# A change to a kernel

A Trainium2 kernel in Tile. Each change is traced through the code before it is run; then its result is given, and at the end why.

## The inputs

From the reference program:

~~~python
D_MODEL = 2048
BATCH = 1
SEQ = 512
DEPTH = 1
CTX_LEN = 256
GRID_W = 64
D_MIX = D_MODEL
W_CONV = D_MIX // 2
W_LRU = D_MIX - W_CONV
N_CONV_GROUPS = 16
N_LRU_HEADS = 16
LRU_HEAD_DIM = W_LRU // N_LRU_HEADS
CONV_A_WIDTH = 3
CONV_A_LEFT = 1
CONV_B_WIDTH = 4
CONV_B_LEFT = 2
LRU_C = 8.0
N_DIR = 2
D_IN_PROJ = 4 * W_CONV + 2 * W_LRU
EPS = 1e-6
kernel_name = "hybrid_conv_rglru_parallel_heads_dit"
_drawn_inputs = setup_inputs
def setup_inputs(seed: int = 0) -> dict:
    key = jax.random.key(seed)
    ks = jax.random.split(key, 20)
    f = jnp.float32
    nrm = lambda k, s, sc: jax.random.normal(k, s, f) * sc
    a0 = jax.random.uniform(ks[17], (DEPTH, N_DIR, W_LRU), f, 0.9, 0.999)
    s = a0 ** (1.0 / LRU_C)
    lru_lambda = jnp.log(s) - jnp.log1p(-s)
    return {
        "x": nrm(ks[0], (BATCH, SEQ, D_MODEL), 1.0),
        "c": nrm(ks[1], (BATCH, D_MODEL), 1.0),
        "ctx": nrm(ks[2], (BATCH, CTX_LEN, D_MODEL), 1.0),
        "c_ctx": nrm(ks[3], (D_MODEL,), 1.0),
        "norm_g": 1.0 + nrm(ks[4], (DEPTH, D_MODEL), 0.02),
        "w_ada": nrm(ks[5], (DEPTH, D_MODEL, 3 * D_MODEL), 0.5 * D_MODEL ** -0.5),
        "b_ada": nrm(ks[6], (DEPTH, 3 * D_MODEL), 0.02),
        "w_in": nrm(ks[7], (DEPTH, D_MODEL, D_IN_PROJ), D_MODEL ** -0.5),
        "w_conv_a": nrm(ks[8], (DEPTH, CONV_A_WIDTH, W_CONV), CONV_A_WIDTH ** -0.5),
        "w_conv_b": nrm(ks[9], (DEPTH, CONV_B_WIDTH, W_LRU), CONV_B_WIDTH ** -0.5),
        "b_conv_b": nrm(ks[10], (DEPTH, W_LRU), 0.02),
        "lru_wa": nrm(ks[11], (DEPTH, N_DIR, N_LRU_HEADS, LRU_HEAD_DIM, LRU_HEAD_DIM), LRU_HEAD_DIM ** -0.5),
        "lru_ba": nrm(ks[12], (DEPTH, N_DIR, W_LRU), 0.02),
        "lru_wx": nrm(ks[13], (DEPTH, N_DIR, N_LRU_HEADS, LRU_HEAD_DIM, LRU_HEAD_DIM), LRU_HEAD_DIM ** -0.5),
        "lru_bx": nrm(ks[14], (DEPTH, N_DIR, W_LRU), 0.02),
        "lru_lambda": lru_lambda,
        "w_out": nrm(ks[15], (DEPTH, D_MIX, D_MODEL), D_MIX ** -0.5),
        "final_g": 1.0 + nrm(ks[16], (D_MODEL,), 0.02),
    }
def setup_inputs(seed=0):
    import zlib
    import numpy as np
    out = dict(_drawn_inputs(seed))
    spreads = {}
    factors = {'norm_g': 5.216,
     'lru_ba': 200.0,
     'lru_bx': 200.0,
     'final_g': 22.976,
     'ctx': 48.584,
     'c_ctx': 64.0,
     'b_conv_b': 64.0,
     'lru_lambda': 24.328,
     'w_conv_b': 7.345,
     'lru_wa': 8.0,
     'lru_wx': 8.0}
    for name, (base, spread) in spreads.items():
        noise = np.random.default_rng([zlib.crc32(name.encode()), seed]).standard_normal(out[name].shape)
        drawn = base * np.exp(spread * noise) if base else spread * noise
        out[name] = __import__('jax').numpy.asarray(drawn.astype(out[name].dtype))
    for name, factor in factors.items():
        out[name] = (out[name] * factor).astype(out[name].dtype)
    return out
~~~

## The kernel

This version passes the check below.

~~~python
from contextlib import ExitStack
import concourse.bass as bass
import concourse.tile as tile
from concourse import mybir
from concourse._compat import with_exitstack
F32 = mybir.dt.float32
F32R = mybir.dt.float32r
AF = mybir.ActivationFunctionType
ALU = mybir.AluOpType
AX = mybir.AxisListType
PSUM = bass.MemoryType.PSUM
D = 2048
KT = D // 128
T = 512
TC = 256
TA = T + TC
NM = 8
GRID_W = 64
EPS = 1e-6
LRU_C = 8.0
PCOLS = [("ng", 16), ("bsc", 16), ("bsh", 16), ("c", 16), ("cc", 16), ("wca", 24), ("wcb", 32),
         ("bcb", 8), ("gb", 32), ("lam", 16)]
POFF = {}
_o = 0
for _n, _w in PCOLS:
    POFF[_n] = (_o, _w)
    _o += _w
NP = _o
A_TILES = [("c", 0), ("u", 0), ("b", 0), ("g", 0), ("c", 1), ("u", 1), ("b", 1)]
_REST = [("g", 1)] + [(n, m) for m in range(2, NM) for n in "cubg"]
N_FIRST = 3
BC_TILES = (_REST[:N_FIRST] + [("v", m) for m in range(NM)] + _REST[N_FIRST:]
            + [("q", m) for m in range(NM)])
NA = len(A_TILES)
W_OFF = {"b": 0, "c": 8, "u": 16, "g": 24, "v": 32, "q": 40}
N_BC = 2 * len(BC_TILES)
N_D = 32
N_GT = 32
NHC = 3
@with_exitstack
def tile_hybrid_layer(ctx, tc, xt, ct, xn, wada, wgt, bgt, wa_, wbc, wout, lruw, par, ident, fg, out):
    nc = tc.nc
    const = ctx.enter_context(tc.tile_pool(name="const", bufs=1))
    stage = ctx.enter_context(tc.tile_pool(name="stage", bufs=3))
    p_lat = tc.tile_pool(name="lat", bufs=16, side="right")
    p_ctx = tc.tile_pool(name="ctxp", bufs=16, side="right")
    s_lat, s_ctx = ExitStack(), ExitStack()
    hl = s_lat.enter_context(p_lat)
    hc = s_ctx.enter_context(p_ctx)
    ctx.enter_context(tc.manual_schedule())
    s_a = ExitStack()
    ta = s_a.enter_context(tc.tile_pool(name="ta", bufs=2))
    pa = ctx.enter_context(tc.tile_pool(name="pa", bufs=6, space=PSUM))
    def raw_tile():
        return stage.tile([128, 1024], F32, name="raw", bufs=5)
    def split(raw, n=1024):
        hi = stage.tile([128, 1024], F32R, name="whi", bufs=3)
        lo = stage.tile([128, 1024], F32R, name="wlo", bufs=3)
        nc.scalar.copy(hi[:, :n], raw[:, :n])
        nc.vector.tensor_tensor(lo[:, :n], raw[:, :n], hi[:, :n].bitcast(F32), op=ALU.subtract)
        return hi, lo
    def mm3(acc, wh, wl, h, n, first, last, **kw):
        nc.tensor.matmul(acc, wh, h[0][:, :n], start=first, stop=False, **kw)
        nc.tensor.matmul(acc, wh, h[1][:, :n], start=False, stop=False, **kw)
        nc.tensor.matmul(acc, wl, h[0][:, :n], start=False, stop=last, **kw)
    pt = const.tile([128, NP], F32, name="pt")
    nc.sync.dma_start(pt, par)
    idt = const.tile([128, 128], F32, name="idt")
    nc.sync.dma_start(idt, ident)
    def pc(name, i=0, n=1):
        o, w = POFF[name]
        return pt[:, o + i:o + i + n]
    xl, xc = [], []
    for k in range(KT):
        t = hl.tile([128, T], F32, name="xhi", bufs=17)
        nc.sync.dma_start(t, xt[k])
        xl.append(t)
    rawa, rawq = {}, {}
    def load_ada(g, p):
        t = ta.tile([128, 4, 256], F32, name="rada", bufs=8)
        nc.sync.dma_start(t.rearrange("p a b -> p (a b)"), wada[g, p])
        rawa[g, p] = t
    def load_wa(k):
        t = raw_tile()
        nc.sync.dma_start(t[:, :NA * 128], wa_[k])
        rawq["a", k] = t
    def load_xc(k):
        t = hc.tile([128, TC], F32, name="xchi", bufs=16 + NHC)
        nc.sync.dma_start(t, ct[k])
        xc.append(t)
    ones32 = const.tile([128, 32], F32, name="ones32")
    nc.vector.memset(ones32, 1.0)
    ones = const.tile([128, 128], F32, name="ones")
    nc.vector.memset(ones, 1.0)
    cmean = const.tile([128, 4], F32, name="cmean")
    nc.vector.memset(cmean[:, 0:2], 1.0 / (32 * D))
    nc.vector.memset(cmean[:, 2:4], 1.0 / D)
    cs = const.tile([128, KT, 32], F32, name="cs")
    nc.vector.memset(cs, 0.0)
    sg0 = const.tile([128, 32], F32, name="sg0")
    o_c = POFF["c"][0]
    nc.scalar.activation(sg0, pt[:, o_c:o_c + 32], AF.Sigmoid)
    for v in range(2):
        nc.vector.tensor_tensor(cs[:, :, v], pc("c", 0, 16) if v == 0 else pc("cc", 0, 16),
                                sg0[:, 16 * v:16 * v + 16], op=ALU.mult)
    bsc1 = const.tile([128, KT], F32, name="bsc1")
    nc.vector.tensor_scalar(bsc1, pc("bsc", 0, KT), 1.0, None, op0=ALU.add)
    lam = pc("lam", 0, 16)
    sp8 = const.tile([128, 16], F32, name="sp8")
    nsp8 = const.tile([128, 16], F32, name="nsp8")
    w0 = const.tile([128, 16], F32, name="w0")
    w1 = const.tile([128, 16], F32, name="w1")
    w2 = const.tile([128, 16], F32, name="w2")
    def softplus():
        nc.scalar.activation(w0, lam, AF.Abs)
        nc.scalar.activation(w0, w0, AF.Exp, scale=-1.0)
        nc.vector.tensor_scalar(w1, w0, 2.0, None, op0=ALU.add)
        nc.vector.reciprocal(w2, w1)
        nc.vector.tensor_tensor(w0, w0, w2, op=ALU.mult)
        nc.vector.tensor_tensor(w1, w0, w0, op=ALU.mult)
        nc.vector.tensor_scalar(w2, w1, 1.0 / 17, 1.0 / 15, op0=ALU.mult, op1=ALU.add)
        for j in range(13, 0, -2):
            nc.vector.tensor_tensor(w2, w2, w1, op=ALU.mult)
            nc.vector.tensor_scalar(w2, w2, 1.0 / j, None, op0=ALU.add)
        nc.vector.tensor_tensor(w2, w2, w0, op=ALU.mult)
        nc.vector.tensor_scalar(w0, lam, -1.0, 0.0, op0=ALU.mult, op1=ALU.max)
        nc.vector.scalar_tensor_tensor(w0, w2, 2.0, w0, op0=ALU.mult, op1=ALU.add)
        nc.vector.tensor_scalar(sp8, w0, LRU_C, None, op0=ALU.mult)
        nc.vector.tensor_scalar(nsp8, w0, -LRU_C, None, op0=ALU.mult)
    softplus()
    aux = pa.tile([128, 512], F32, name="bacc")
    acc = [pa.tile([128, 512], F32, name="bacc") for i in range(NA - 2)]
    accp = pa.tile([128, 2, 512], F32, name="plru", bufs=1)
    acc += [accp[:, 0, :], accp[:, 1, :]]
    cq = {}
    def rsqrt_cols(pool, ms, n, nm):
        s = pool.tile([128, n], F32, name="rq_s" + nm)
        r = pool.tile([128, n], F32, name="rq_r" + nm)
        u = pool.tile([128, n], F32, name="rq_u" + nm)
        nc.scalar.activation(s, ms, AF.Sqrt)
        nc.vector.reciprocal(r, s)
        nc.vector.tensor_tensor(u, r, r, op=ALU.mult)
        nc.vector.tensor_tensor(u, u, ms, op=ALU.mult)
        nc.vector.tensor_scalar(u, u, -0.5, 1.5, op0=ALU.mult, op1=ALU.add)
        nc.vector.tensor_tensor(r, r, u, op=ALU.mult)
        return r
    wsp = {}
    gq = [None]
    def split_a(k):
        wsp["a", k] = split(rawq.pop(("a", k)), NA * 128)
    for p in range(4):
        load_ada(0, p)
    load_wa(0)
    for p in range(4):
        load_ada(1, p)
    load_wa(1)
    gs = const.tile([128, KT, 2], F32, name="gs")
    sh = const.tile([128, KT, 2], F32, name="sh")
    hlat, hctx = [None] * KT, [None] * KT
    def ada(g, p):
        for j in range(4):
            nc.tensor.matmul(aux[32 * j:32 * j + 32, 0:256], cs[:, 4 * p + j, :], rawa[g, p][:, j, :],
                             start=p == 0, stop=p == 3, skip_group_check=True)
        if p == 3:
            st = ta.tile([128, 256], F32, name="sada")
            nc.scalar.copy(st, aux[:, 0:256])
            rawa["s", g] = st
    for k in range(KT):
        sq = ta.tile([128, T], F32, name="sq", bufs=4)
        nc.scalar.activation(sq, xl[k], AF.Square)
        j = k % 4
        nc.tensor.matmul(acc[6][32 * j:32 * j + 32, :], ones32, sq, start=k < 4, stop=k >= KT - 4,
                         skip_group_check=True)
    ssum = ta.tile([128, T], F32, name="sq", bufs=4)
    nc.vector.tensor_copy(ssum, acc[6])
    for j in range(4):
        nc.tensor.matmul(acc[5][:, 2 * j:2 * j + 2], ssum[:, 128 * j:128 * j + 128], cmean[:, 0:2],
                         start=True, stop=True, skip_group_check=True)
    ms = ta.tile([128, 4], F32, name="ms")
    nc.vector.tensor_scalar(ms, acc[5][:, 0:8:2], EPS, None, op0=ALU.add)
    rl = rsqrt_cols(ta, ms, 4, "l")
    ada(0, 0)
    for j in range(4):
        nc.tensor.transpose(acc[4][:, 128 * j:128 * j + 128], rl[:, j:j + 1].to_broadcast([128, 128]), idt)
    rinvB = ta.tile([128, T], F32, name="rinvB", bufs=1)
    nc.scalar.copy(rinvB, acc[4])
    for p in range(1, 4):
        ada(0, p)
    def ada_t(g):
        st = rawa["s", g]
        for h in range(2):
            nc.tensor.transpose(aux[:, 256 + 128 * h:384 + 128 * h], st[:, 128 * h:128 * h + 128], idt)
        m = ta.tile([128, 2, 2], F32, name="mods")
        v = aux[:, 256:512].rearrange("p (s q v) -> p s v q", s=2, q=4)[:, :, 0:2, :]
        nc.vector.tensor_reduce(m, v, axis=AX.X, op=ALU.add)
        nc.vector.tensor_scalar(gs[:, g, :], m[:, 0, :], bsc1[:, g:g + 1], pc("ng", g), op0=ALU.add, op1=ALU.mult)
        nc.vector.tensor_scalar(sh[:, g, :], m[:, 1, :], pc("bsh", g), None, op0=ALU.add)
    def make_h(k, v, x, rb, n, hi, lo):
        nc.vector.scalar_tensor_tensor(x, x, gs[:, k, v:v + 1], rb, op0=ALU.mult, op1=ALU.mult)
        nc.scalar.activation(hi, x, AF.Identity, bias=sh[:, k, v:v + 1])
        nc.vector.scalar_tensor_tensor(lo, x, sh[:, k, v:v + 1], hi.bitcast(F32), op0=ALU.add,
                                       op1=ALU.subtract)
    def h_lat(k):
        hi = hl.tile([128, T], F32R, name="xhi", bufs=17)
        lo = hl.tile([128, T], F32R, name="hlo")
        make_h(k, 0, xl[k], rinvB, T, hi, lo)
        hlat[k] = (hi, lo)
    def h_ctx(ks):
        for k in ks:
            nc.vector.scalar_tensor_tensor(xc[k], xc[k], gs[:, k, 1:2], cq["b"], op0=ALU.mult, op1=ALU.mult)
        for k in ks:
            hctx[k] = (hc.tile([128, TC], F32R, name="xchi", bufs=16 + NHC), hc.tile([128, TC], F32R, name="hclo"))
            nc.scalar.activation(hctx[k][0], xc[k], AF.Identity, bias=sh[:, k, 1:2])
        for k in ks:
            nc.vector.scalar_tensor_tensor(hctx[k][1], xc[k], sh[:, k, 1:2], hctx[k][0].bitcast(F32),
                                           op0=ALU.add, op1=ALU.subtract)
    def ctx_sq(k):
        t = ta.tile([128, TC], F32, name="sqc", bufs=4) if k else const.tile([128, TC], F32, name="sqc0")
        nc.scalar.activation(t, xc[k], AF.Square)
        if k == 0:
            cq["s"] = t
        else:
            nc.gpsimd.tensor_tensor(cq["s"], cq["s"], t, op=ALU.add)
    def ctx_stat():
        ps = pa.tile([128, 512], F32, name="bacc")
        for j in range(2):
            nc.tensor.matmul(ps[:, 2 * j:2 * j + 2], cq["s"][:, 128 * j:128 * j + 128], cmean[:, 2:4],
                             start=True, stop=True, skip_group_check=True)
        m2 = tq[0].tile([128, 2], F32, name="msc")
        nc.vector.tensor_scalar(m2, ps[:, 0:4:2], EPS, None, op0=ALU.add)
        cq["r"] = rsqrt_cols(tq[0], m2, 2, "c")
    def ctx_stat2():
        ps = pa.tile([128, 512], F32, name="bacc")
        for j in range(2):
            nc.tensor.transpose(ps[:, 128 * j:128 * j + 128], cq["r"][:, j:j + 1].to_broadcast([128, 128]), idt)
        cq["b"] = tq[0].tile([128, TC], F32, name="rinvC")
        nc.scalar.copy(cq["b"], ps[:, :TC])
    def main_a(k, j):
        hi, lo = wsp["a", k]
        s = slice(128 * j, 128 * j + 128)
        mm3(acc[j], hi[:, s], lo[:, s], hlat[k], T, k == 0, k == KT - 1)
    def piece_src(s):
        if s < N_BC:
            return wbc[s]
        return wout[s - N_BC]
    NS = N_BC + N_D
    def load_piece(s):
        t = raw_tile()
        nc.sync.dma_start(t, piece_src(s))
        rawq[s] = t
    def split_piece(s):
        raw = rawq.pop(s)
        if s >= N_BC:
            c = (s - N_BC) // 8
            r3 = raw.rearrange("p (k n) -> p k n", k=2)
            g = gq[0][:, None, 512 * c:512 * c + 512].to_broadcast([128, 2, 512])
            nc.vector.tensor_tensor(r3, r3, g, op=ALU.mult)
        wsp[s] = split(raw)
    ada_t(0)
    h_lat(0)
    split_a(0)
    ada(1, 0)
    ada(1, 1)
    for k in range(KT):
        if k + 2 < KT:
            for p in range(4):
                load_ada(k + 2, p)
            load_wa(k + 2)
        else:
            load_piece(k + 2 - KT)
            for kk in range(8 * (k - 14), 8 * (k - 14) + 8):
                load_xc(kk)
        main_a(k, 0)
        if k + 1 < KT:
            split_a(k + 1)
            ada(k + 1, 2)
            ada(k + 1, 3)
        else:
            split_piece(0)
        main_a(k, 1)
        if k + 1 < KT:
            ada_t(k + 1)
            h_lat(k + 1)
        for j in range(2, 6):
            main_a(k, j)
        if k + 2 < KT:
            ada(k + 2, 0)
            ada(k + 2, 1)
        main_a(k, 6)
    for kk in range(KT):
        ctx_sq(kk)
    split_piece(1)
    s_a.close()
    yp = ctx.enter_context(tc.tile_pool(name="yp", bufs=8, reuse_waits="tile"))
    gp = ctx.enter_context(tc.tile_pool(name="gp", bufs=1, reuse_waits="tile"))
    s_c = ExitStack()
    tq = [s_c.enter_context(tc.tile_pool(name="tcx", bufs=1, reuse_waits="tile"))]
    s_l = ExitStack()
    lp = [None]
    gacc = gp.tile([128, D], F32, name="gacc")
    nc.gpsimd.memset(gacc, 0.0)
    nc.sync.dma_start(gacc[0:1, :], bgt)
    yA = [None] * NM
    xb = [None] * NM
    cur = {}
    def rows(ap):
        return ap.rearrange("p (r w) -> p r w", w=GRID_W)
    def ev_c(m, ps):
        cur["c"] = tq[0].tile([128, T], F32, name="ctile")
        nc.scalar.copy(cur["c"], ps)
    def ev_u(m, ps):
        cu = tq[0].tile([128, T], F32, name="cutile")
        nc.vector.tensor_tensor(cu, cur["c"], ps, op=ALU.mult)
        y = yp.tile([128, T], F32, name="yA")
        yA[m] = y
        w = lambda j: pc("wca", 3 * m + j)
        yr, cr = rows(y), rows(cu)
        nc.vector.tensor_scalar(y, cu, w(1), None, op0=ALU.mult)
        nc.vector.scalar_tensor_tensor(yr[:, :, 1:], cr[:, :, :-1], w(0), yr[:, :, 1:], op0=ALU.mult, op1=ALU.add)
        nc.vector.scalar_tensor_tensor(yr[:, :, :-1], cr[:, :, 1:], w(2), yr[:, :, :-1], op0=ALU.mult, op1=ALU.add)
    def ev_b(m, ps):
        nc.vector.tensor_tensor(yA[m], yA[m], ps, op=ALU.mult)
    def gate(y, ps):
        sgt = tq[0].tile([128, T], F32, name="sgt", bufs=1)
        nc.scalar.activation(sgt, ps, AF.Sigmoid)
        nc.vector.tensor_tensor(sgt, sgt, ps, op=ALU.mult)
        nc.vector.tensor_tensor(y, y, sgt, op=ALU.mult)
    def ev_g(m, ps):
        gate(yA[m], ps)
    def ev_q(m, ps):
        gate(xb[m][:, :T], ps)
    def conv_b(o, x, m):
        w = lambda j: pc("wcb", 4 * m + j)
        nc.vector.tensor_scalar(o, x, w(2), pc("bcb", m), op0=ALU.mult, op1=ALU.add)
        for j, (so, si) in ((1, (slice(1, None), slice(None, -1))), (0, (slice(2, None), slice(None, -2))),
                            (3, (slice(None, -1), slice(1, None)))):
            nc.vector.scalar_tensor_tensor(o[:, :, so], x[:, :, si], w(j), o[:, :, so], op0=ALU.mult, op1=ALU.add)
    def ev_v(m, ps, psc):
        t = yp.tile([128, TA], F32, name="xb")
        xb[m] = t
        conv_b(rows(t[:, :T]), rows(ps), m)
        conv_b(t[:, None, T:], psc[:, None, :TC], m)
    EV = {"c": ev_c, "u": ev_u, "b": ev_b, "g": ev_g, "q": ev_q, "v": ev_v}
    lwq = {}
    def lw_load(m):
        t = lp[0].tile([128, 512], F32, name="lwr")
        nc.sync.dma_start(t, lruw[m])
        lwq[m] = t
    lru = {}
    def l_prep(m):
        raw = lwq.pop(m)
        hi = lp[0].tile([128, 512], F32R, name="lwh")
        lo = lp[0].tile([128, 512], F32R, name="lwl")
        nc.scalar.copy(hi, raw)
        nc.vector.tensor_tensor(lo, raw, hi.bitcast(F32), op=ALU.subtract)
        xs = []
        for h in range(2):
            a, b = slice(64 * h, 64 * h + 64), slice(64 - 64 * h, 128 - 64 * h)
            t = lp[0].tile([128, TA], F32R, name=f"xs{h}")
            nc.scalar.copy(t[a], xb[m][a])
            nc.vector.tensor_tensor(t[b], xb[m][a], t[a].bitcast(F32), op=ALU.subtract)
            xs.append(t)
        lru.update(w=(hi, lo), xs=xs)
    def l_gate(m, d, h):
        hi, lo = lru["w"]
        x = lru["xs"][h]
        if h == 0:
            lru["r", d] = lp[0].tile([128, TA], F32, name="lr", bufs=2)
            lru["i", d] = lp[0].tile([128, TA], F32, name="li", bufs=2)
        ps = pa.tile([128, 2, 512], F32, name="plru", bufs=1)
        pf = ps.rearrange("p a b -> p (a b)")
        s = slice(128 * (2 * d + h), 128 * (2 * d + h) + 128)
        nc.tensor.matmul(pf[:, 0:T], hi[:, s], x[:, 0:T], start=True, stop=False)
        nc.tensor.matmul(pf[:, T:TA], hi[:, s], x[:, T:TA], start=True, stop=False)
        nc.tensor.matmul(pf[:, 0:T], lo[:, s], x[:, 0:T], start=False, stop=True)
        nc.tensor.matmul(pf[:, T:TA], lo[:, s], x[:, T:TA], start=False, stop=True)
        b = pc("gb", 4 * m + 2 * d + h)
        o = slice(64 * h, 64 * h + 64)
        nc.scalar.activation(lru["r", d][o], pf[0:64, :TA], AF.Sigmoid, bias=b[0:64])
        nc.scalar.activation(lru["i", d][o], pf[64:128, :TA], AF.Sigmoid, bias=b[64:128])
    def l_ix(m, d):
        nc.gpsimd.tensor_tensor(lru["i", d], lru["i", d], xb[m], op=ALU.mult)
    def l_exp(m):
        for d in range(2):
            lru["t", d] = lp[0].tile([128, TA], F32, name="lt", bufs=2)
            nc.scalar.activation(lru["t", d], lru["r", d], AF.Tanh, scale=sp8[:, 2 * m + d:2 * m + d + 1])
        for d in range(2):
            nc.scalar.activation(lru["r", d], lru["r", d], AF.Exp, scale=nsp8[:, 2 * m + d:2 * m + d + 1])
    def l_mul(m):
        for d in range(2):
            x = lp[0].tile([128, TA], F32, name="lx")
            nc.gpsimd.tensor_tensor(x, lru["r", d], lru["r", d], op=ALU.mult)
            nc.vector.scalar_tensor_tensor(lru["t", d], x, 1.0, lru["t", d], op0=ALU.add, op1=ALU.mult)
    def l_sqrt(m):
        for d in range(2):
            nc.scalar.activation(lru["t", d], lru["t", d], AF.Sqrt)
    def l_scan(m):
        for d in range(2):
            a, b, i = lru["r", d], lru["t", d], lru["i", d]
            nc.vector.tensor_tensor(b, b, i, op=ALU.mult)
            if d == 0:
                nc.vector.tensor_tensor_scan(i[:, T:TA], a[:, T:TA], b[:, T:TA], 0.0, ALU.mult, ALU.add)
                nc.vector.tensor_tensor_scan(i[:, :T], a[:, :T], b[:, :T], i[:, TA - 1:TA], ALU.mult, ALU.add)
            else:
                nc.vector.tensor_tensor_scan(i[:, ::-1], a[:, ::-1], b[:, ::-1], 0.0, ALU.mult, ALU.add)
        nc.vector.tensor_tensor(xb[m][:, :T], lru["i", 0][:, :T], lru["i", 1][:, :T], op=ALU.add)
    gtq = {}
    def gt_load(i):
        t = raw_tile()
        nc.sync.dma_start(t, wgt[i])
        gtq[i] = t
    def gt_acc(i):
        k, h = divmod(i, 2)
        s = slice(1024 * h, 1024 * h + 1024)
        nc.vector.scalar_tensor_tensor(gacc[:, s], gtq.pop(i), cs[:, k, 0:1], gacc[:, s], op0=ALU.mult, op1=ALU.add)
    def gt_sum(j):
        p = pa.tile([128, 512], F32, name="bacc")
        s = slice(512 * j, 512 * j + 512)
        nc.tensor.matmul(p, ones, gacc[:, s], start=True, stop=True)
        nc.scalar.copy(gacc[:, s], p)
        gq[0] = gacc
    S_C0 = 2 * (N_FIRST + NM)
    bg = {}
    def at(step, f, *args):
        bg.setdefault(step, []).append((f, args))
    for m in range(NM):
        b = S_C0 + 7 * m
        if m:
            at(b, l_sqrt, m - 1)
        at(b, l_prep, m)
        if m:
            at(b + 1, l_scan, m - 1)
        for i in range(4):
            at(b + 1 + i, l_gate, m, i // 2, i % 2)
        at(b + 3, l_ix, m, 0)
        at(b + 5, l_ix, m, 1)
        at(b + 5, l_exp, m)
        if m + 1 < NM:
            at(b + 5, lw_load, m + 1)
        at(b + 6, l_mul, m)
    at(S_C0 + 7 * NM, l_sqrt, NM - 1)
    at(S_C0 + 7 * NM + 1, l_scan, NM - 1)
    for i in range(N_GT):
        at(3 + 2 * i, gt_load, i)
        at(4 + 2 * i, gt_acc, i)
    for j in range(4):
        at(3 + 2 * N_GT + j, gt_sum, j)
    at(2, ctx_stat)
    at(3, ctx_stat2)
    at(3, h_ctx, range(0, 3))
    at(4, h_ctx, range(3, 6))
    at(4, h_ctx, range(6, 9))
    at(5, h_ctx, range(9, 12))
    at(5, h_ctx, range(12, 15))
    at(5, h_ctx, range(15, 16))
    S_Y = S_C0 + 7 * NM + 2
    dp1 = []
    def open_dp1():
        s_l.close()
        dp1.append(ctx.enter_context(tc.tile_pool(name="dp1", bufs=8, reuse_waits="tile")))
        tq[0] = dp1[0]
    at(S_Y, open_dp1)
    for k in range(8):
        at(S_Y + (k >= 4), lambda k=k: y_split(dp1[0], k))
    evq = [lambda n=n, m=m, j=j: EV[n](m, acc[j]) for j, (n, m) in enumerate(A_TILES)]
    pend = None
    accs = {}
    yhl = [None] * KT
    s_y = ExitStack()
    qp = [None]
    def y_src(k):
        return yA[k] if k < NM else xb[k - NM][:, :T]
    def y_split(pool, k):
        hi = pool.tile([128, T], F32R, name="yhi")
        lo = pool.tile([128, T], F32R, name="ylo")
        nc.scalar.copy(hi, y_src(k))
        nc.vector.tensor_tensor(lo, y_src(k), hi.bitcast(F32), op=ALU.subtract)
        yhl[k] = (hi, lo)
    load_piece(2)
    for s in range(N_BC):
        ti, half = divmod(s, 2)
        n, m = BC_TILES[ti]
        if s + 3 < NS:
            load_piece(s + 3)
        if s == S_C0:
            s_ctx.close()
            s_c.close()
            lp[0] = s_l.enter_context(tc.tile_pool(name="lp", bufs=1, reuse_waits="tile"))
            tq[0] = lp[0]
            lw_load(0)
        if s + 2 < NS:
            split_piece(s + 2)
        for _ in range(min(len(evq), 4 if s == 0 else 2)):
            evq.pop(0)()
        hi, lo = wsp.pop(s)
        if half == 0:
            accs[ti] = [pa.tile([128, 512], F32, name="bacc")]
            if n == "v":
                accs[ti].append(pa.tile([128, 512], F32, name="bacc"))
        for k in range(8):
            kk = 8 * half + k
            w = slice(128 * k, 128 * k + 128)
            mm3(accs[ti][0], hi[:, w], lo[:, w], hlat[kk], T, kk == 0, kk == KT - 1)
        if n == "v":
            for k in range(8):
                kk = 8 * half + k
                w = slice(128 * k, 128 * k + 128)
                mm3(accs[ti][1][:, :TC], hi[:, w], lo[:, w], hctx[kk], TC, kk == 0, kk == KT - 1)
        if pend is not None:
            pn, pm, pacc = pend
            EV[pn](pm, *pacc)
            pend = None
        if half == 1:
            pend = (n, m, accs.pop(ti))
        for f, args in bg.pop(s, []):
            f(*args)
    assert not bg
    EV[pend[0]](pend[1], *pend[2])
    s_lat.close()
    dp = ctx.enter_context(tc.tile_pool(name="dp", bufs=8, side="right", reuse_waits="tile"))
    dr = ctx.enter_context(tc.tile_pool(name="dr", bufs=1, side="right", reuse_waits="tile"))
    xr = [dr.tile([128, D], F32, name=f"xr{t}") for t in range(4)]
    fgb = dr.tile([128, D], F32, name="fgb")
    ss = dr.tile([128, 4, 4], F32, name="ss")
    def d_ev(c, t, ps):
        s = slice(512 * c, 512 * c + 512)
        nc.vector.tensor_tensor(xr[t][:, s], xr[t][:, s], ps, op=ALU.add)
        sqd = dr.tile([128, 512], F32, name="dsq", bufs=1)
        nc.scalar.activation(sqd, xr[t][:, s], AF.Square, accum_out=ss[:, t, c:c + 1])
        if c < 3:
            nc.gpsimd.tensor_tensor(xr[t][:, s], xr[t][:, s], fgb[:, s], op=ALU.mult)
    fst = dr.tile([128, 4, 4], F32, name="fst")
    def fin0(t):
        a = fst[:, t, :]
        nc.vector.tensor_reduce(a[:, 0:1], ss[:, t, 0:3], axis=AX.X, op=ALU.add)
        nc.vector.tensor_scalar(a[:, 0:1], a[:, 0:1], 1.0 / D, EPS, op0=ALU.mult, op1=ALU.add)
    def fin(t):
        a = fst[:, t, :]
        ms, q, r = a[:, 1:2], a[:, 2:3], a[:, 3:4]
        nc.vector.tensor_scalar(ms, ss[:, t, 3:4], 1.0 / D, a[:, 0:1], op0=ALU.mult, op1=ALU.add)
        nc.scalar.activation(q, ms, AF.Sqrt)
        nc.vector.reciprocal(r, q)
        nc.vector.scalar_tensor_tensor(q, r, ms, r, op0=ALU.mult, op1=ALU.mult)
        nc.vector.tensor_scalar(q, q, -0.5, 1.5, op0=ALU.mult, op1=ALU.add)
        nc.vector.tensor_tensor(r, r, q, op=ALU.mult)
        o = xr[t]
        nc.scalar.activation(o[:, :1024], o[:, :1024], AF.Copy, scale=r)
        nc.vector.scalar_tensor_tensor(o[:, 1536:], o[:, 1536:], r, fgb[:, 1536:], op0=ALU.mult, op1=ALU.mult)
        nc.vector.tensor_scalar(o[:, 1024:1536], o[:, 1024:1536], r, None, op0=ALU.mult)
        nc.sync.dma_start(out[t][:, :1024], o[:, :1024])
        nc.sync.dma_start(out[t][:, 1024:], o[:, 1024:])
    pend = None
    tailw = {}
    for q in range(N_D):
        s = N_BC + q
        c, kp = divmod(q, 8)
        if s + 3 < NS:
            load_piece(s + 3)
        if s + 2 < NS:
            split_piece(s + 2)
        if kp == 0:
            accs = [pa.tile([128, 512], F32, name="bacc") for _ in range(2 if c % 2 else 4)]
            if c % 2:
                pp = pa.tile([128, 2, 512], F32, name="plru", bufs=1)
                accs += [pp[:, 0, :], pp[:, 1, :]]
        if q < 5:
            nc.sync.dma_start(*((xr[q], xn[q]) if q < 4 else (fgb, fg)))
        hi, lo = wsp.pop(s)
        def dmm(t, kp, hi, lo):
            for i in range(2):
                kk = 2 * kp + i
                yh, yl = yhl[kk]
                ts = slice(128 * t, 128 * t + 128)
                w = slice(512 * i, 512 * i + 512)
                nc.tensor.matmul(accs[t], yh[:, ts], hi[:, w], start=kk == 0, stop=False)
                nc.tensor.matmul(accs[t], yh[:, ts], lo[:, w], start=False, stop=False)
                nc.tensor.matmul(accs[t], yl[:, ts], hi[:, w], start=False, stop=kk == KT - 1)
        if c == 3 and kp >= 5:
            tailw[kp] = (hi, lo)
            if kp == 7:
                for t in range(4):
                    fin0(t)
                for t in range(4):
                    for kq in range(5, 8):
                        dmm(t, kq, *tailw[kq])
                    d_ev(3, t, accs[t])
                    fin(t)
        else:
            for t in range(4):
                dmm(t, kp, hi, lo)
        if c == 0:
            for k in range(2 * kp + 8, 2 * kp + 10):
                if k < KT:
                    y_split(dp, k)
        if pend is not None and kp < 4:
            d_ev(pend[0], kp, pend[1][kp])
            if kp == 3:
                pend = None
        if kp == 7:
            pend = (c, accs)
def _layout(np, x, c, ctx, c_ctx, norm_g, w_ada, b_ada, w_in, w_conv_a, w_conv_b, b_conv_b,
            lru_wa, lru_ba, lru_wx, lru_bx, lru_lambda, w_out, final_g):
    ca = np.ascontiguousarray
    a = {}
    a["xt"] = ca(x[0].T.reshape(KT, 128, T))
    a["ct"] = ca(ctx[0].T.reshape(KT, 128, TC))
    a["xn"] = ca(x[0].reshape(4, 128, D))
    w = w_ada[0]
    shp, scp, gtp = w[:, :D], w[:, D:2 * D], w[:, 2 * D:]
    g = np.stack([scp.reshape(4, 4, 128, KT, 128), shp.reshape(4, 4, 128, KT, 128)], axis=4)
    a["wada"] = ca(g.transpose(3, 0, 2, 1, 4, 5).reshape(KT, 4, 128, 1024))
    a["wgt"] = ca(gtp.reshape(KT, 128, 2, 1024).transpose(0, 2, 1, 3).reshape(2 * KT, 128, 1024))
    a["bgt"] = ca(b_ada[0, 2 * D:].reshape(1, D))
    wi = w_in[0].reshape(KT, 128, 48, 128)
    a["wa_"] = ca(wi[:, :, [W_OFF[n] + m for n, m in A_TILES], :].reshape(KT, 128, NA * 128))
    wb = wi[:, :, [W_OFF[n] + m for n, m in BC_TILES], :].reshape(2, 8, 128, len(BC_TILES), 128)
    a["wbc"] = ca(wb.transpose(3, 0, 2, 1, 4).reshape(N_BC, 128, 1024))
    wo = w_out[0].reshape(8, 2, 128, 4, 512)
    a["wout"] = ca(wo.transpose(3, 0, 2, 1, 4).reshape(N_D, 128, 1024))
    wl = np.stack([lru_wa[0], lru_wx[0]], axis=3).reshape(2, NM, 2, 64, 128)
    wl = wl.transpose(1, 3, 0, 2, 4).reshape(NM, 64, 512)
    a["lruw"] = ca(np.concatenate([wl, wl], axis=1))
    col = lambda v: v.reshape(-1, 128).T
    gb = np.concatenate([lru_ba[0].reshape(2, NM, 2, 64), lru_bx[0].reshape(2, NM, 2, 64)], axis=3)
    parts = {
        "ng": col(norm_g[0]), "bsc": col(b_ada[0, D:2 * D]), "bsh": col(b_ada[0, :D]), "c": col(c[0]),
        "cc": col(c_ctx), "wca": w_conv_a[0].reshape(3, NM, 128).transpose(2, 1, 0).reshape(128, 24),
        "wcb": w_conv_b[0].reshape(4, NM, 128).transpose(2, 1, 0).reshape(128, 32), "bcb": col(b_conv_b[0]),
        "gb": gb.transpose(3, 1, 0, 2).reshape(128, 32),
        "lam": lru_lambda[0].reshape(2, NM, 128).transpose(2, 1, 0).reshape(128, 16),
    }
    a["par"] = ca(np.concatenate([parts[n] for n, _ in PCOLS], axis=1))
    a["ident"] = np.eye(128, dtype=np.float32)
    a["fg"] = ca(np.broadcast_to(final_g, (128, D)))
    return a
_ORDER = ["xt", "ct", "xn", "wada", "wgt", "bgt", "wa_", "wbc", "wout", "lruw", "par", "ident", "fg"]
def kernel(**inputs):
    import numpy as np
    import concourse.bacc as _bacc
    from concourse.bass_utils import run_bass_kernel_spmd as _run
    a = _layout(np, **{k: np.asarray(v) for k, v in inputs.items()})
    nc = _bacc.Bacc("TRN2", target_bir_lowering=False, num_devices=1)
    args = [nc.dram_tensor("in_" + n, a[n].shape, mybir.dt.from_np(a[n].dtype), kind="ExternalInput").ap()
            for n in _ORDER]
    o = nc.dram_tensor("out_0", (4, 128, D), F32, kind="ExternalOutput").ap()
    with tile.TileContext(nc) as tc:
        tile_hybrid_layer(tc, *args, o)
    r = _run(nc, [{"in_" + n: a[n] for n in _ORDER}], core_ids=[0])
    return r.results[0]["out_0"].reshape(1, T, D)
~~~

## The check

Each version is built for the chip and then run in the instruction-level simulator with its race detector on. The run must end, and the outputs must be finite and agree with the reference within bounds. A version can fail by a data race, a semaphore race, a deadlock, NaN or inf, wrong values, a read of memory that it has not written, or a refusal by the build. The simulator fills memory that was never written with NaN and refuses most reads of bytes that still belong to an earlier tile. Tile gives a tile its slot at its first write; tiles of one tag take their slots in the order in which the code first writes them, while other ready work may be reordered; a deadlock over slots is found when the kernel is built.

## Change 1, to the kernel above

~~~diff
--- before.py
+++ after.py
@@ -61,12 +61,10 @@
         return hi, lo
     def mm3(acc, wh, wl, h, n, first, last, **kw):
         nc.tensor.matmul(acc, wh, h[0][:, :n], start=first, stop=False, **kw)
-        nc.tensor.matmul(acc, wh, h[1][:, :n], start=False, stop=False, **kw)
-        nc.tensor.matmul(acc, wl, h[0][:, :n], start=False, stop=last, **kw)
+        nc.tensor.matmul(acc, wl, h[0][:, :n], start=False, stop=False, **kw)
+        nc.tensor.matmul(acc, wh, h[1][:, :n], start=False, stop=last, **kw)
     pt = const.tile([128, NP], F32, name="pt")
-    nc.sync.dma_start(pt, par)
     idt = const.tile([128, 128], F32, name="idt")
-    nc.sync.dma_start(idt, ident)
     def pc(name, i=0, n=1):
         o, w = POFF[name]
         return pt[:, o + i:o + i + n]
@@ -74,6 +72,9 @@
     for k in range(KT):
         t = hl.tile([128, T], F32, name="xhi", bufs=17)
         nc.sync.dma_start(t, xt[k])
+        if k == 5:
+            nc.sync.dma_start(pt, par)
+            nc.sync.dma_start(idt, ident)
         xl.append(t)
     rawa, rawq = {}, {}
     def load_ada(g, p):
@@ -180,12 +181,13 @@
     nc.vector.tensor_scalar(ms, acc[5][:, 0:8:2], EPS, None, op0=ALU.add)
     rl = rsqrt_cols(ta, ms, 4, "l")
     ada(0, 0)
+    ada(0, 1)
     for j in range(4):
         nc.tensor.transpose(acc[4][:, 128 * j:128 * j + 128], rl[:, j:j + 1].to_broadcast([128, 128]), idt)
     rinvB = ta.tile([128, T], F32, name="rinvB", bufs=1)
     nc.scalar.copy(rinvB, acc[4])
-    for p in range(1, 4):
-        ada(0, p)
+    ada(0, 2)
+    ada(0, 3)
     def ada_t(g):
         st = rawa["s", g]
         for h in range(2):
@@ -215,7 +217,7 @@
             nc.vector.scalar_tensor_tensor(hctx[k][1], xc[k], sh[:, k, 1:2], hctx[k][0].bitcast(F32),
                                            op0=ALU.add, op1=ALU.subtract)
     def ctx_sq(k):
-        t = ta.tile([128, TC], F32, name="sqc", bufs=4) if k else const.tile([128, TC], F32, name="sqc0")
+        t = ta.tile([128, TC], F32, name="sqc", bufs=12) if k else const.tile([128, TC], F32, name="sqc0")
         nc.scalar.activation(t, xc[k], AF.Square)
         if k == 0:
             cq["s"] = t
@@ -299,7 +301,6 @@
     lp = [None]
     gacc = gp.tile([128, D], F32, name="gacc")
     nc.gpsimd.memset(gacc, 0.0)
-    nc.sync.dma_start(gacc[0:1, :], bgt)
     yA = [None] * NM
     xb = [None] * NM
     cur = {}
@@ -445,6 +446,7 @@
         at(4 + 2 * i, gt_acc, i)
     for j in range(4):
         at(3 + 2 * N_GT + j, gt_sum, j)
+    at(1, lambda: nc.sync.dma_start(gacc[0:1, :], bgt))
     at(2, ctx_stat)
     at(3, ctx_stat2)
     at(3, h_ctx, range(0, 3))
@@ -559,8 +561,11 @@
         if s + 2 < NS:
             split_piece(s + 2)
         if kp == 0:
-            accs = [pa.tile([128, 512], F32, name="bacc") for _ in range(2 if c % 2 else 4)]
-            if c % 2:
+            if pend is not None:
+                for t in range(2):
+                    d_ev(pend[0], t, pend[1][t])
+            accs = [pa.tile([128, 512], F32, name="bacc") for _ in range(2 if c == 1 else 4)]
+            if c == 1:
                 pp = pa.tile([128, 2, 512], F32, name="plru", bufs=1)
                 accs += [pp[:, 0, :], pp[:, 1, :]]
         if q < 5:
@@ -592,9 +597,9 @@
             for k in range(2 * kp + 8, 2 * kp + 10):
                 if k < KT:
                     y_split(dp, k)
-        if pend is not None and kp < 4:
-            d_ev(pend[0], kp, pend[1][kp])
-            if kp == 3:
+        if pend is not None and kp < 2:
+            d_ev(pend[0], kp + 2, pend[1][kp + 2])
+            if kp == 1:
                 pend = None
         if kp == 7:
             pend = (c, accs)
~~~

### Trace

**Step 1. The hunks, in order.**
1. `mm3`: the `wl*h[0]` and `wh*h[1]` products swap places, and `stop=last` moves to the second. Touches every `acc`/`accs` bank that uses it.
2. The loads of `pt` and `idt` leave their `tile()` lines.
3. They come back inside the `xt` loop, after `xt[5]`, on the same queue.
4. `ada(0, 1)` moves ahead of the four transposes into `acc[4]`; `ada(0, 2)` and `ada(0, 3)` stay behind. Bank: `aux`.
5. Tag `sqc` in `ta` goes from 4 to 12 slots of 1,024 bytes.
6. The `bgt` load into `gacc[0:1, :]` leaves its place after the memset.
7. It returns as a background call at step 1.
8. In the output phase, `d_ev` for t = 0, 1 moves to the top of kp = 0; c = 3 takes four `bacc` tiles instead of two and a `plru`.
9. The remaining `d_ev` calls run at kp = 0 and 1 with index kp + 2.

**Step 2. `mm3`.** Is the accumulation group still well formed? At k = 0 the first product carries `start=True` and the next two add. At k = 8 all three add. At k = 15 the third carries `stop=True`. The PSUM page of the Trainium skill says only the first matmul of a group clears the written bits and the last flag changes nothing on the chip. Operands pair as before: `wh` with both halves, `wl` with the high half. Only the rounding order differs. Both halves of `hlat[k]` are written by `make_h` before `main_a(k, 0)`, and both halves of `hctx` are written by `h_ctx` by step 5, while the first "v" tile (ti = 3) starts at s = 6. Closed.

**Step 3. `pt` and `idt`.** Does anything read either before its write? Between `tile()` and the loop stand only the definition of `pc` and the `xt` loads. The first reader is `nc.scalar.activation(sg0, pt[:, o_c:o_c + 32], AF.Sigmoid)`, after the loop. `if k == 5` is reached once, since KT is 16. The loop variable is `t`, so neither name is overwritten. `idt` is first read by the transposes into `acc[4]`. Each has its own tag in `const`, with one slot and one tile, so no slot order changes. Closed.

**Step 4. `ada(0, 1)`.** Four rows of `aux` hold open groups, one per quadrant, begun at p = 0 with `start`. Do the transposes clear their bits? They write `acc[4]`, another `bacc` tile and therefore another bank, while `aux` columns 256 and up are only written by `ada_t`, after p = 3. At p = 1, `start` is false and the four matmuls add to partitions 32j. `rawa[0, 1]` is loaded by `load_ada(0, p)` earlier, one of the eight `rada` tiles then held. `st` is copied at p = 3, after all four. The transposes still follow `rl`, and PE order among the rest is free of cycles: `ada(0, 1)` needs only `cs` and a load.

**Step 5. `sqc` and space.** Per partition, while `ta` is open and the context pool too:
- const: 768 (192 columns) + 512 + 128 + 512 + 32 + 2048 + 128 + 64 + 5·64 + 128 + 128 + 1024 = 5,792.
- stage: 5·4096 + 3·4096 + 3·4096 = 45,056.
- lat: 17·2048 + 16·2048 = 67,584.
- ctxp: 19·1024 + 16·1024 = 35,840.
- ta: rada 32,768; sq 8,192; ms 64; three `rq_` tags 192; rinvB 2,048; sada 2,048; mods 64; sqc 12,288. Sum 57,664.

The total is 211,936. The SBUF page of the Trainium skill gives 224 KiB less 16 KiB, or 212,992. It fits with 1,056 bytes to spare, with small tiles rounded to 32 bytes. A coarser rounding or a hidden reservation above 1 KiB would break it. As a cross-check, the unchanged next phase (yp 40,960, gp 8,192, tcx about 7,300, on the same 154,272) already reaches about 210,750. The margin thus shrinks by only about 1.2 KiB against what fits already. This remains the one thin place for a refusal.

In use, fifteen `sqc` tiles (k = 1 to 15) are made. The thirteenth waits for the add of the first on GpSimd, which waits on nothing later. No cycle.

**Step 6. `bgt`.** Is `gacc` row 0 written before it is summed, and after the memset? Code order: `nc.gpsimd.memset(gacc, 0.0)` before the loop, the load at the end of s = 1, and `gt_acc(0)` at step 4. Both are accesses of the tracked tile, so the load waits for the memset and `gt_acc(0)` waits for the load. `bg.pop(1)` runs the lambda with no arguments, and nothing is left for `assert not bg`. Does the SP queue stall in a circle? The load waits for the memset, which waits for the releases of `ta` tiles under `gacc`. Those depend on context loads issued during k = 14 and 15, earlier on that queue. No circle. Row 0 has the same bytes and shape `[1, D]` as before.

**Step 7. The output phase, PSUM slots.** Tag `bacc` has 6 slots and `plru` one pair, 8 banks in all.
- c = 0: four `bacc`, call them 0 to 3. `pend` is None, so no early `d_ev`. The last evacuation of the previous phase precedes this loop.
- c = 1, q = 8: `d_ev(0, 0)` and `d_ev(0, 1)`, then two `bacc` (4, 5) and `plru`. `d_ev(0, 2)` follows at the end of kp = 0 and `d_ev(0, 3)` at kp = 1.
- c = 2, q = 16: `d_ev(1, 0)` and `d_ev(1, 1)` read 4 and 5. Four new tiles take 0 to 3, all read during c = 1. The `plru` halves are read at kp = 0 and 1.
- c = 3, q = 24: four tiles are needed. Slots 4 and 5 were read at q = 16. Slots 0 and 1 are read by `d_ev(2, 0)` and `d_ev(2, 1)`, which stand in code before the first `dmm`. Slots 2 and 3 stay held until `d_ev(2, 2)` and `d_ev(2, 3)`.

Does a write at q = 24 need a slot released only later in the code? Need 4, available 2 + 2, so none does. Without the early pair it would deadlock; with it the count closes.

**Step 8. Coverage of `d_ev` and waits.** For every c below 3 the t values are 0, 1 (top), 2 (kp 0), 3 (kp 1): each once. `pend` becomes None at kp = 1, and the condition `kp == 0` with a non-None `pend` occurs once per c. `pend[1]` still names the old list, as `accs` is rebound to a new list. c = 3 is evacuated in the tail with `accs[t]`, which now holds four separate banks.

Is DVE caught in a circle at q = 8? `split_piece(s + 2)` is issued first, then `d_ev(0, 0)`, which waits for PE to finish q = 7. The splits for q = 7 to 10 stand earlier in DVE and ACT order; q = 10's split waits for the third slot, freed by PE at q = 7. PE at q = 7 needs nothing after that point. Closed.

`xr[0..3]` and `fgb` are loaded at q = 0 to 4, before q = 8. `ss[:, t, 0:3]` is complete at c = 3, kp = 1, while `fin0` runs at kp = 7. One `dsq` slot is reused by ACT alone. DVE reads one PSUM operand per instruction, as allowed.

**Step 9. Weighing.** No fault was found. The riskiest new access is the first write of c = 3's third and fourth accumulators, closed by the `d_ev(pend[0], t, pend[1][t])` lines placed before them. The remaining doubt is the 1,056 bytes left in SBUF, which would show as a refusal by the build. The forecast is a pass.

Verdict before the run: it passes the check (chance of passing: 88 in 100).

### Result

The version passed the check.

## Why change 1 passed

A near version was refused by the build:

~~~text
ValueError: Not enough space for pool "ta" with 59.3125 kb per partition, max_allocated=0 in MemoryType.SB. There was 57.1875 kb per partition left
  Pool allocated at kernel.py:52
  line 652, in kernel: tile_hybrid_layer(tc, *args, o)
~~~

From that version to this one:

~~~diff
--- before.py
+++ after.py
@@ -218,5 +218,5 @@
                                            op0=ALU.add, op1=ALU.subtract)
     def ctx_sq(k):
-        t = ta.tile([128, TC], F32, name="sqc", bufs=15) if k else const.tile([128, TC], F32, name="sqc0")
+        t = ta.tile([128, TC], F32, name="sqc", bufs=12) if k else const.tile([128, TC], F32, name="sqc0")
         nc.scalar.activation(t, xc[k], AF.Square)
         if k == 0:
~~~

The version holds because `ta` still fits while `const`, `stage` and both right-side pools are open. The deciding line is `t = ta.tile([128, TC], F32, name="sqc", bufs=12) if k else ...`. One slot is 256 × 4 = 1,024 bytes, so twelve take 12,288 and `ta` adds up to 57,664 bytes, or 56.3125 KiB.

The near version differs only in `bufs=15`. Its three extra slots add exactly 3 KiB, which gives the message's "59.3125 kb per partition" against "57.1875 kb per partition left". It missed by 2.125 KiB; this one clears by 0.875 KiB (896 bytes), so a thirteenth slot would not fit. The rule comes from the message: a pool reserves all slots of its tags and must fit in what the open pools leave.

The other tight place is the output phase at c = 3, which asks for four `bacc` tiles. Slots 4 and 5 are free after q = 16, and the early `d_ev(pend[0], t, pend[1][t])` for t = 0, 1 releases two more before the first `dmm`. No run shows what happens without those lines (not run).

On a chip. No chip run of this version is shown, and a pass in the simulator leaves that open.

The trace in hindsight. The forecast was right. Step 5 decided it: its `ta` sum of 57,664 bytes equals the message's 59.3125 KiB less 3 KiB. Its margin is false: "1,056 bytes to spare" should be 896, since 57.1875 KiB is 58,560 bytes. Either the open pools take 160 bytes more than its 154,272, or the space is 160 bytes less than its 212,992; the message does not say which. Step 9 repeats "1,056 bytes left". Step 3 is also wrong that "The loop variable is `t`": the loop variable is `k` and `t` names the tile, but neither overwrites `pt` or `idt`, so its conclusion stands. The result settles the doubt over a refusal. Step 7's count of four slots (two free, two released early) agrees with the code; its "Without the early pair it would deadlock" is not run.

To carry over. When a change raises `bufs` on a tag in a pool that opens beside large open pools, add up the pool in bytes and compare it with what is left; here three slots of 1,024 bytes separate a build from a refusal.
